# A change to a kernel

A Trainium2 kernel in raw Bass. Each change is traced through the code before it is run; then its result is given, and at the end why.

## The inputs

From the reference program:

~~~python
D_MODEL = 1024
BATCH = 1
SEQ = 2048
DEPTH = 2
DEC_BATCH = 8
DEC_SEQ = 1
PAST_LEN = 4096
PAGE_SIZE = 128
HEAD_DIM = 64
GROUP_W = D_MODEL // 4
CONV_W = GROUP_W
CONV_K = 3
RWKV_W = GROUP_W
RWKV_HEADS = RWKV_W // HEAD_DIM
LORA_W = 64
LORA_A = 64
RWKV_SHIFT_W = 3 * RWKV_W + LORA_W + LORA_A
MLA_HEADS = GROUP_W // HEAD_DIM
Q_RANK = 256
KV_RANK = 128
NOPE_DIM = 64
ROPE_DIM = 32
V_DIM = HEAD_DIM
MLA_W = MLA_HEADS * V_DIM
N_MEM = 256
MEM_HEADS = 4
MEM_W = MEM_HEADS * HEAD_DIM
D_MIX = CONV_W + RWKV_W + MLA_W + MEM_W
IN_SPLITS = (CONV_W, CONV_W, CONV_W, CONV_W, RWKV_SHIFT_W, RWKV_W, Q_RANK, KV_RANK, ROPE_DIM, MLA_W, MEM_W, MEM_W)
D_IN = 4 * CONV_W + RWKV_SHIFT_W + RWKV_W + Q_RANK + KV_RANK + ROPE_DIM + MLA_W + 2 * MEM_W
RWKV_SPLITS = (RWKV_W, RWKV_W, RWKV_W, LORA_W, LORA_A)
Q_BLOCK = 128
RMS_EPS = 1e-6
LNX_EPS = 64e-5
ROPE_BASE = 10000.0
DECAY_SCALE = 0.6065306597
MLA_SCALE = (NOPE_DIM + ROPE_DIM) ** -0.5
NEG_INF = -1e30
~~~

The reference program's inputs, by name, type and shape:

~~~text
x_prompt: float32 [1, 2048, 1024]
x_sample: float32 [8, 1, 1024]
cache_ckv: float32 [2, 320, 128, 128]
cache_krope: float32 [2, 320, 128, 32]
cache_mem_k: float32 [2, 8, 256, 4, 64]
cache_mem_v: float32 [2, 8, 256, 4, 64]
state_conv: float32 [2, 8, 2, 256]
state_rwkv_shift: float32 [2, 8, 896]
state_rwkv: float32 [2, 8, 4, 64, 64]
page_table: int32 [8, 32]
mem_prompt: float32 [1, 256, 1024]
pre_norm_g: float32 [2, 1024]
post_norm_g: float32 [2, 1024]
w_in: float32 [2, 1024, 3360]
w_out: float32 [2, 1024, 1024]
conv_w: float32 [2, 3, 256]
rwkv_mu: float32 [2, 896]
rwkv_w0: float32 [2, 256]
rwkv_w2: float32 [2, 64, 256]
rwkv_a0: float32 [2, 256]
rwkv_a2: float32 [2, 64, 256]
rwkv_k_k: float32 [2, 256]
rwkv_k_a: float32 [2, 256]
rwkv_r_k: float32 [2, 4, 64]
rwkv_lnx_g: float32 [2, 256]
rwkv_lnx_b: float32 [2, 256]
mla_q_norm_g: float32 [2, 256]
mla_w_uq: float32 [2, 256, 384]
mla_kv_norm_g: float32 [2, 128]
mla_w_uk: float32 [2, 128, 4, 64]
mla_w_uv: float32 [2, 128, 4, 64]
mem_norm_g: float32 [2, 1024]
w_mem_k: float32 [2, 1024, 256]
w_mem_v: float32 [2, 1024, 256]
~~~

## The kernel

This version passes the check below. Parts that the changes do not touch are left out, as marked.

~~~python
from contextlib import ExitStack
import concourse.bass as bass
import numpy as np
from concourse import mybir
F32 = mybir.dt.float32
BF16 = mybir.dt.bfloat16
I32 = mybir.dt.int32
ALU = mybir.AluOpType
ACT = mybir.ActivationFunctionType
AX = mybir.AxisListType.X
MULT, ADD, SUB, POW, MAX, MIN = ALU.mult, ALU.add, ALU.subtract, ALU.pow, ALU.max, ALU.min
P = 128
D = 1024
KD = D // P
L = 2
S = 2048
NS = 8
T = 256
NB = S // T
# ... lines 20 to 22 left out
NH = 4
PAST, PAGE, NPHYS = 4096, 128, 320
NPG = PAST // PAGE
R, RD, NOPE = 128, 32, 64
# ... lines 27 to 34 left out
GROUPS = [("wlal", 1792, 128), ("k", 1280, 256), ("r", 1024, 256), ("v", 1536, 256), ("ckv", 2432, 192),
          ("qd", 2176, 256), ("mq", 2848, 256), ("cx", 512, 256), ("cc", 256, 256), ("cb", 0, 256),
          ("cg", 768, 256), ("rg", 1920, 256), ("ag", 2592, 256), ("mg", 3104, 256)]
NG = len(GROUPS)
TILES = [(g, i, 128 * i, min(128, w - 128 * i)) for g, (_, _, w) in enumerate(GROUPS) for i in range((w + 127) // 128)]
NTILES = len(TILES)
BY_ACT = {"wlal", "k", "r", "v", "ckv", "qd", "mq", "cx"}
ACT_TILES = [t for t, x in enumerate(TILES) if GROUPS[x[0]][0] in BY_ACT]
LAST = [max(t for t, x in enumerate(TILES) if x[0] == g) for g in range(NG)]
DVE_TILES = [t for t, x in enumerate(TILES) if GROUPS[x[0]][0] not in BY_ACT]
OUT_ORDER = [0, 1, 4, 5, 6, 7, 2, 3]
PAIRS = [t for t, x in enumerate(TILES) if t < 17 and x[1] == 0 and GROUPS[x[0]][2] == 256]
NPAIR = len(PAIRS)
# ... lines 48 to 66 left out
def loads_of_slot(g):
    return 16 * sum(2 if GROUPS[q][1] == 0 else 1 for q in range(g % 2, g + 1, 2))
# ... lines 69 to 96 left out
class Block:
    def __init__(self, l, block, m=None, e=None):
        self.m, self.e = m, e
        self.l, self.block, self.prompt = l, block, block is not None
        self.px = l * IT + block + 1 if self.prompt else l * IT
        self.ot = l * IT + (block if self.prompt else NB)
        if self.prompt:
            self.it, self.ip, self.tok, self.n, self.tiles = l * NB + block, l * NB + block, block * T, T, 2
        else:
            self.n, self.tiles = NS, 1
        self.ns = NS if block == 0 else 0
        self.unit = l * NS + block - 1 if block else None
        self.steps = 0
        self.turns = self.prompt and block + 1 < NB
        self.last = self.prompt and block + 1 == NB
        self.bank = 0 if self.last else 4
        self.fast = bool(block)
        self.fp = l * (NB - 1) + block - 1 if self.fast else None
class Sig:
    def __init__(self, ctx, nc, name, n, base=0):
        self.h, self.n, self.base = ctx.enter_context(nc.semaphore(name)), n, base
    def at(self, it, k):
        return it * self.n + (k + self.base)
def build_program(nc, a):
    ctx = ExitStack()
    with ctx:
        def sb(name, shape, dt=F32):
            return ctx.enter_context(nc.sbuf_tensor(name, shape, dt))
        begun = []
        def sig(name, n, base=0):
            s = Sig(ctx, nc, name, n, base)
            if base:
                begun.append(s)
# ... lines 130 to 138 stand in the diff
        pr = sb("pr", [P, 7, T + 1])
        halo = sb("halo", [P, 7])
# ... lines 141 to 156 left out
        postg = sb("postg", [P, D])
        cs = sb("cs", [NOPE + RD, 2, T])
        xin = sb("xin", [P, 2, D])
# ... lines 160 to 185 left out
        PP = [ctx.enter_context(nc.psum_tensor(f"bank{i}", [P, 512], F32)) for i in range(8)]
        tsum = wout[:, :, :].rearrange("p a (b k t) -> p (a b) k t", b=2, k=KD // 2)
# ... lines 188 to 214 left out
        PTe = [[whole(t) for t in (T1, T2, T3, eP)],
               [pr[:, 2 * i:2 * i + 2, 1:1 + T].rearrange("p a (b q) -> p a b q", b=2) for i in range(3)] + [whole(Ls)]]
# ... lines 217 to 219 left out
        shn = Q96f[0:NS, 0:896]
        cvn = qr[0:2 * NS, 0, :]
# ... lines 222 to 228 stand in the diff
        pieces = [Gf[:, 0:1024], Gf[:, 1024:2048], KRf, Sm[:, :, :].rearrange("p a k -> p (a k)")]
        krg = OO[:, :, :].rearrange("p a t -> p (a t)")
# ... lines 231 to 238 left out
        woutq = [wout[:, 0, :], wout[:, 1, :], flat4(PT), flat4(XX)]
        woutd = [wout[:, 0, :], wout[:, 1, :]] + [winf[:, i * D:(i + 1) * D] for i in range(4)] \
            + [kv[:, 6144 + i * D:6144 + (i + 1) * D] for i in range(2)]
# ... lines 242 to 245 left out
        def small(o, k, rows=slice(0, P)):
            return kv[rows, 7680 + o:7680 + o + k * NS].rearrange("p (k b) -> p k b", b=NS)
# ... lines 248 to 257 left out
        def K(name, n=None, m=P):
            w = dict(CONSTS)[name] if n is None else n
# ... lines 260 to 265 left out
        mgram = K("mgram").rearrange("p (a q) -> p a q", a=3)
        mlev = K("mlev").rearrange("p (a q) -> p a q", a=6)
# ... lines 268 to 274 stand in the diff
        s_mw = sig("memory_weights_loaded", 32)
        s_vt = sig("vectors_transposed", 1)
# ... lines 277 to 279 left out
        s_mem = {n: sig("mem_" + n, c, int(n == "out")) for n, c in dict(ss=2, xn=2, tp=2, hT=1, kv=2, kvr=1, kt=1, out=64, pw=2, pr=2).items()}
# ... lines 281 to 294 left out
        s_wi = [sig(f"w_in_loaded{i}", loads_of_slot(NG - 2 + i)) for i in range(2)]
        s_pj = sig("projected", NTILES, base=1)
        s_pa = sig("projection_read", NTILES)
# ... lines 298 to 304 stand in the diff
        s_sac = sig("sample_scalar_steps_done", max(SAC.values()))
        s_spo = sig("sample_roots_done", 3)
        s_sbk = sig("sample_banks_read", 5)
        s_scs = sig("sample_rope_loaded", 48)
# ... lines 309 to 317 stand in the diff
        s_sqd = sig("squares_summed", 3)
        s_bor = sig("bonus_read", 1)
# ... lines 320 to 324 left out
        s_kc = sig("rotary_columns_copied", 1)
# ... lines 326 to 374 left out
        s_wou = sig("w_out_used", KD, base=1)
# ... lines 376 to 401 left out
        s_dxe = sig("decode_exponentials", 1)
# ... lines 403 to 409 stand in the diff
        def sample_rows(l):
            return xres[l, S:S + NS, :] if l else a["x_sample"][:, 0, :]
        blk = ctx.enter_context(nc.Block())
        def prompt_loop(eng, body, l):
            for m in range(NB // 2):
                for e in range(2):
                    body(Block(l, m * 2 + e, m, e), m, e)
# ... lines 417 to 435 left out
        def _(sp):
            for s in begun:
                sp.sem_inc(s.h, 1)
            sp.dma_start(cst[:, :], a["cst"]).then_inc(s_const.h, 16)
            sp.dma_start(fmask[:, :], a["fm"]).then_inc(s_const.h, 16)
            sp.wait_ge(s_const.h, 32)
            def memory_loads(l):
                sl = bass.ds(l, 1)
                sp.wait_ge(s_pj.h, s_pj.at(l * NB, 0))
                sp.dma_start(memx, a["mem_prompt"][0].rearrange("(t p) d -> p t d", p=P)).then_inc(s_mtl.h, 16)
                def rows(name, src):
                    n = dict(VECS)[name]
                    sp.dma_start(vecrow[VOFF[name]:VOFF[name] + n, :], src.rearrange("a (n p) -> (a n) p", p=P)).then_inc(s_lvl.h, 16)
                sp.wait_ge(s_vr.h, s_vr.at(l, 0))
                rows("pre", a["pre_norm_g"][sl, :])
                rows("conv", a["conv_w"][sl].rearrange("a k c -> a (k c)"))
                rows("mu", a["rwkv_mu"][sl, :])
                rows("w0", a["rwkv_w0"][sl, :])
                rows("a0", a["rwkv_a0"][sl, :])
                rows("kk", a["rwkv_k_k"][sl, :])
                rows("ka", a["rwkv_k_a"][sl, :])
                rows("rk", a["rwkv_r_k"][sl].rearrange("a h d -> a (h d)"))
                rows("lg", a["rwkv_lnx_g"][sl, :])
                rows("lb", a["rwkv_lnx_b"][sl, :])
                rows("qn", a["mla_q_norm_g"][sl, :])
                rows("kn", a["mla_kv_norm_g"][sl, :])
                rows("mn", a["mem_norm_g"][sl, :])
                wm = kv[:, 0:4096].rearrange("p (k n) -> p k n", k=KD)
# ... lines 464 to 469 left out
            for l in range(L):
                sl = bass.ds(l, 1)
                count = [0]
                def put(dst, src):
                    sp.dma_start(dst, src).then_inc(s_lw.h, 16)
# ... lines 475 to 478 left out
                def load_x(px, tok):
                    sp.wait_ge(s_xn.h, s_xn.at(px, 0))
                    if px == l * IT + 2:
                        sp.sem_inc(s_x.h, 16)
# ... lines 483 to 489 stand in the diff
                for p in (0, RD, NOPE):
                    sp.dma_start(scs[p:p + RD, :, :], csd[:, :, S:S + NS].rearrange("c p t -> p c t")).then_inc(s_scs.h, 16)
                put(postg[:, :], a["post_norm_g"][sl, :].broadcast_to([P, D]))
# ... lines 493 to 502 left out
                def block(B):
                    rope_rows(B)
                    for g in range(2 if B.block else 0, NG):
# ... lines 506 to 517 stand in the diff
                    for p in (0, NOPE):
                        sp.dma_start(cs[p:p + RD, :, 0:n], csd[:, :, bass.ds(tok, n)].rearrange("c p t -> p c t")).then_inc(s_cs.h, 16)
                def store_rows(ot, tok):
                    sp.wait_ge(s_of.h, s_of.at(ot, 1))
                    o = xres[l + 1:l + 2, bass.ds(tok, T), :].rearrange("a (t p) d -> p (a t) d", p=P)
                    sp.dma_start(o, xin[:, :, :]).then_inc(s_od.h, 16)
                def memory_rows(u, it):
                    sp.wait_ge(s_lvr.h, s_lvr.at(it, 1))
                    b = u % NS
                    sp.dma_start(dmk[:, :, :], a["cache_mem_k"][sl, b].rearrange("a (t p) h d -> p (a t) (h d)", p=P)).then_inc(s_dml.h, 16)
# ... lines 528 to 533 stand in the diff
                        sp.wait_ge(s_pj.h, s_pj.at(ip, LAST[g - 2] + 1))
# ... lines 535 to 541 stand in the diff
                        sp.wait_ge(s_wou.h, s_wou.at(it, 0))
                    elif i < 4 and last:
                        sp.wait_ge(s_pj.h, s_pj.at(ip, 25))
# ... lines 545 to 552 left out
                def prompt_block(B, m, e):
                    block(B)
                    if B.block + 1 < NB:
# ... lines 556 to 558 left out
                    if B.block + 1 < NB:
# ... lines 560 to 562 left out
                    if B.turns:
# ... lines 564 to 566 left out
                    sp.dma_start(xin[:, :, :], prompt_rows(l, B.tok)).then_inc(s_xl.h, 16)
                    for i in range(6, KD):
# ... lines 569 to 595 left out
                B = Block(l, None)
                if l + 1 < L:
# ... lines 598 to 606 left out
                sp.dma_start(xin[0:NS, 0, :], sample_rows(l)).then_inc(s_xl.h, 16)
            sp.wait_ge(s_od.h, L * IT * s_od.n + 1)
            sp.wait_ge(s_state.h, L * s_state.n + 1)
            sp.wait_ge(s_sts.h, L * s_sts.n)
            sp.wait_ge(s_co.h, L * NB * s_co.n + 1)
            sp.wait_ge(s_sco.h, L * s_sco.n)
            sp.wait_ge(s_mem["out"].h, L * s_mem["out"].n + 1)
        @blk.tensor
        def _(pe):
            def mm(out, lhsT, rhs, start=True, stop=True):
                return pe.matmul(out, lhsT, rhs, start=start, stop=stop, skip_group_check=True)
# ... lines 618 to 622 left out
            def turn_memory(l):
                for j in range(2):
                    pe.wait_ge(s_mem["xn"].h, s_mem["xn"].at(l, j + 1))
                    for dt in range(KD):
# ... lines 627 to 629 left out
            def turn_x(px, j, k=1, bank=6):
# ... lines 631 to 633 left out
                for dt in range(KD):
# ... lines 635 to 638 left out
            def tile(B, t, k0=0, k1=KD):
                g, i, c, f = TILES[t]
                bank = tile_bank(t)
                if k0 == 0:
                    if i == 0:
                        pe.wait_ge(s_wi[g % 2].h, s_wi[g % 2].at(B.ip, loads_of_slot(g)))
                    if f == 64:
                        pe.wait_ge(s_kc.h, s_kc.at(B.ip, 1))
                    if B.fast and t in (7, 8):
                        pe.wait_ge(s_pp.h, s_pp.at(B.fp, 2))
                    elif B.fast and t in (17, 18):
                        pe.wait_ge(s_pp.h, s_pp.at(B.fp, NPAIR))
# ... lines 651 to 661 left out
                        pe.wait_ge(s_pa.h, s_pa.at(B.ip, t - 1))
                if f == 64:
# ... lines 664 to 688 stand in the diff
                elif i in (2, 3, 5):
                    pe.wait_ge(s_pp.h, s_pp.at(B.fp, {2: 1, 3: 3, 5: 4}[i]))
                elif i == 4:
# ... lines 692 to 711 stand in the diff
                    pe.wait_ge(s_sbk.h, s_sbk.at(B.l, B.block))
                if B.fast:
# ... lines 714 to 737 left out
            def rest(B, n):
# ... lines 739 to 773 left out
                    else:
                        tile(B, 19 + (s - 34) // 8, (s - 34) % 8, (s - 34) % 8 + 1)
# ... lines 776 to 782 stand in the diff
                                  pr[r0:r0 + 64, 6, 1:1 + B.n])
                last.then_inc(s_lo.h, 1)
# ... lines 785 to 794 left out
            def rwkv_chunks(B):
                ip = B.ip
                if B.fast:
                    pe.wait_ge(s_pp.h, s_pp.at(B.fp, 6))
# ... lines 799 to 802 left out
                def natural(j):
# ... lines 804 to 806 left out
                    for p in range(2):
                        for i, src in enumerate((pr[:, 4 + p, 1 + j * P:1 + (j + 1) * P], Kt[:, p, j * P:(j + 1) * P],
                                                 Bp[:, p, j * P:(j + 1) * P])):
                            tr(PP[4 + p][:, i * P:(i + 1) * P], src, P)
# ... lines 811 to 822 left out
                def grams(j):
                    for p in range(2):
                        for col, src in ((0, Bp), (P, Kt)):
                            for c in range(2):
                                for h in range(2):
                                    last = mm(PP[2 * j + h][half(c), p * T + col:p * T + col + P], src[half(h), p, tok(j, c)],
# ... lines 829 to 1222 left out
            pe.wait_ge(s_const.h, 32)
            for l in range(L):
# ... lines 1225 to 1228 left out
                pe.wait_ge(s_mem["hT"].h, s_mem["hT"].at(l, 1))
# ... lines 1230 to 1282 left out
        def _(v):
# ... lines 1284 to 1294 left out
            def normalise_memory(l):
                for j in range(2):
                    v.wait_ge(s_mem["ss"].h, s_mem["ss"].at(l, j + 1))
                    last = v.tensor_scalar(st[:, 4 + j:5 + j], st[:, j:j + 1], 1.0 / D, EPS, MULT, ADD)
                    inverse_roots(s_mem["pw"], s_mem["pr"], last, l, j + 1)
# ... lines 1300 to 1302 left out
            def take_memory(l):
# ... lines 1304 to 1306 left out
                last.then_inc(s_mem["hT"].h, 1)
            def seen_tiles(B, k):
                v.wait_ge(s_pa.h, s_pa.at(B.ip, k))
            def token_sums(B):
                h = [[hT[:, a * 4:(a + 1) * 4, j * P:(j + 1) * P] for j in range(2)] for a in range(2)]
                v.wait_ge(s_hT.h, s_hT.at(B.px + 1, 2))
                v.wait_ge(s_wou.h, s_wou.at(B.ot, 6))
                v.tensor_tensor(tsum[:, 0], h[0][1], h[0][0], SUB)
                v.tensor_tensor(tsum[:, 2], h[1][1], h[0][1], SUB)
                drain()
                v.tensor_tensor(tsum[:, 1], h[1][1], tsum[:, 0], SUB)
                drain()
                v.tensor_tensor(tsum[:, 3], h[1][0], tsum[:, 1], SUB).then_inc(s_tc.h, 1)
            def take_pair(B, i, dst):
                t = PAIRS[i]
                X, Y = (PP[tile_bank(t + a)][:, :].rearrange("p (q t) -> p q t", q=4) for a in range(2))
                v.wait_ge(s_p1.h, s_p1.at(B.fp, i + 1))
                v.tensor_tensor(dst[:, 0, :].rearrange("p (a t) -> p a t", a=2), X[:, 1:3, :],
                                first[i % 2].unsqueeze(1).broadcast_to([P, 2, P]), ADD)
                drain()
                v.wait_ge(s_pj.h, s_pj.at(B.ip, t + 2))
                v.tensor_tensor(partial, Y[:, 0:2, :], dst[:, 0, P:T].unsqueeze(1).broadcast_to([P, 2, P]), ADD)
                drain()
                v.tensor_tensor(dst[:, 0, P:T], Y[:, 2, :], partial[:, 0, :], ADD)
                v.tensor_tensor(dst[:, 1, 0:P], Y[:, 3, :], partial[:, 1, :], ADD)
                v.tensor_tensor(dst[:, 1, P:T], Y[:, 0, :], partial[:, 1, :], ADD).then_inc(s_pp.h, 1)
                drain()
            def shift(B, a0, a1, seen):
                n = B.n
                if B.fast and a1 - a0 == 2:
                    take_pair(B, seen // 2 - 1, pr[:, a0:a1, 1:1 + n])
                else:
                    seen_tiles(B, seen)
                cur = pr[:, a0:a1, 1:1 + n]
                d = T3[:, 0:a1 - a0, 0:n]
                v.tensor_copy(halo[:, a0:a1], pr[:, a0:a1, n:n + 1].rearrange("p a o -> p (a o)"))
                v.tensor_tensor(d, pr[:, a0:a1, 0:n], cur, SUB)
# ... lines 1344 to 1347 left out
                v.tensor_copy(pr[:, a0:a1, 0:1], halo[:, a0:a1].unsqueeze(2)).then_inc(s_shift.h, 1)
                drain()
            def rwkv_prepare(B):
                it, n = B.it, B.n
                kx, rx, vx = (pr[:, i:i + 2, 1:1 + n] for i in (2, 0, 4))
# ... lines 1353 to 1362 left out
                    decode_memory_scores(B.unit)
                shift(B, 4, 6, 7)
# ... lines 1365 to 1371 stand in the diff
                for p in range(2):
                    v.tensor_tensor_scan(Ls[:, p, :], K("scan"), sw[:, p, :], 0.0, MULT, ADD)
                drain()
                v.tensor_tensor(T3[:, :, :], Ls[:, :, :], sw[:, :, :], SUB).then_inc(s_sg.h, 1)
                if B.fast:
# ... lines 1377 to 1393 left out
                if B.fast:
# ... lines 1395 to 1416 left out
                if B.fast:
# ... lines 1418 to 1426 left out
            def bonus(B):
                n = B.n
                v.wait_ge(s_sqd.h, s_sqd.at(B.it, 3))
                v.tensor_tensor(bon[:, :, 0:n], halves(3, n), pr[:, 4:6, 1:1 + n], MULT).then_inc(s_bor.h, 1)
# ... lines 1431 to 1437 left out
            def convolution_input(B):
                if not B.fast:
# ... lines 1440 to 1474 left out
            def rwkv_chunks(B):
# ... lines 1476 to 1480 left out
                for j in range(2):
# ... lines 1482 to 1496 left out
                    for c in range(2):
                        Q, X = slice(64 * c, 64 * c + 64), slice(64 - 64 * c, 128 - 64 * c)
# ... lines 1499 to 1501 left out
                    v.tensor_tensor(xi, K("id64").unsqueeze(1).broadcast_to([P, 2 * NH, 64]), xi, SUB).then_inc(s_grr.h, 1)
# ... lines 1503 to 1506 left out
                for lev in range(5):
# ... lines 1508 to 1514 left out
                    for j in range(2):
# ... lines 1516 to 1521 left out
                        v.tensor_tensor(XI[j][:, 0, 2:4, :], XI[j][:, 0, 2:4, :], d, SUB).then_inc(s_xxr.h, 1)
                    drain()
                for j in range(2):
                    for c in range(2):
                        Q = slice(64 * c, 64 * c + 64)
# ... lines 1527 to 1648 left out
            def sample_latents(B):
# ... lines 1650 to 1679 left out
                src = PP[1][:, 0:32].rearrange("p (h b) -> p b h", h=NH)
# ... lines 1681 to 1746 left out
            def sample_states(l, steps):
# ... lines 1748 to 1750 left out
                for i in steps:
                    spread(l, i)
                    v.wait_ge(s_spe.h, s_spe.at(l, SPE["spread"] + i))
                    for q in range(2):
                        rows = PP[q][:, :].rearrange("p (a j) -> p a j", j=64)
# ... lines 1756 to 1821 left out
            def decode_shift(n):
# ... lines 1823 to 1830 left out
                v.tensor_tensor(sd[:, 40:48].rearrange("p (t h) -> p t h", t=2), sd[:, 64:72].rearrange("p (t h) -> p t h", t=2),
                                PP[7][:, 404:408].unsqueeze(1).broadcast_to([P, 2, NH]), SUB).then_inc(s_dm2.h, 1)
# ... lines 1833 to 1846 left out
            def sample_memory(l):
                v.reciprocal(msum[:, :, :, :].rearrange("p b a h -> p (b a h)"), msum[:, :, :, :].rearrange("p b a h -> p (b a h)"))
                drain()
                for h in range(2):
                    H = slice(64 * h, 64 * h + 64)
# ... lines 1852 to 1865 left out
            v.wait_ge(s_const.h, 32)
# ... lines 1867 to 1946 left out
        def _(act):
            ctx.enter_context(nc.allow_non_contiguous_dma(reason="rows of small states"))
            act.wait_ge(s_const.h, 32)
            for l in range(L):
                sl, sn = bass.ds(l, 1), bass.ds(l + 1, 1)
                def memory_squares(l):
                    act.wait_ge(s_mtl.h, s_mtl.at(l, 16))
                    for j in range(2):
                        act.activation(junk[:, j * D:(j + 1) * D], memx[:, j, :], ACT.Square, accum_out=st[:, j:j + 1]).then_inc(s_mem["ss"].h, 1)
# ... lines 1956 to 1965 left out
                def sum_squares(px, tiles=2, out=flat3(OO)):
# ... lines 1967 to 1970 left out
                    for j in range(tiles):
                        if j:
                            act.drain()
                        act.activation(out[:, 0:D], rows_of(px)[:, j, :], ACT.Square, accum_out=st[:, j:j + 1]).then_inc(s_ss.h, 2 // tiles)
# ... lines 1975 to 1980 left out
                def take_h(px, j, cols, k=1, bank=6):
                    act.wait_ge(s_xt.h, s_xt.at(px, j + k))
                    w = cols.stop - cols.start
                    for dt in range(KD):
                        last = act.mul(hT[:, dt, cols], PP[bank + dt // 4][:, (dt % 4) * P:(dt % 4) * P + w], V("pre", dt))
# ... lines 1986 to 1988 left out
                def take_tile(B, t, o):
                    f = TILES[t][3]
                    bank = tile_bank(t)
                    act.wait_ge(s_pj.h, s_pj.at(B.ip, t + 1))
                    if f == 64:
                        if B.ns:
# ... lines 1995 to 2001 left out
                    if B.ns:
                        act.activation(sproj[0:f, t, :], PP[bank][0:f, T:T + NS], ACT.Copy)
                    tiles = {7: 7, 17: 9}.get(t, 1) if B.fast else 1
                    act.activation(o, PP[bank][0:o.shape[0], 0:T], ACT.Copy).then_inc(s_pa.h, tiles)
                def copy_first(B, i):
                    act.wait_ge(s_px.h, s_px.at(B.fp, i + 1))
                    if i >= 2:
                        act.wait_ge(s_pp.h, s_pp.at(B.fp, i - 1))
                    act.activation(first[i % 2], PP[tile_bank(PAIRS[i])][:, 0:P], ACT.Copy).then_inc(s_p1.h, 1)
                def begin(B):
                    it, n, w = B.it, B.n, min(B.n, P)
                    dst = {"wlal": pr[:, 6:7], "k": pr[:, 2:4], "r": pr[:, 0:2], "v": pr[:, 4:6], "qd": qd,
                           "mq": mq, "cx": cxs}
                    def take(name):
                        for t, (g, i, c, f) in enumerate(TILES):
                            if GROUPS[g][0] != name:
                                continue
                            if B.fast and t in PAIRS:
                                copy_first(B, PAIRS.index(t))
# ... lines 2021 to 2032 left out
                    def halves(bank, m, parts=P):
# ... lines 2034 to 2040 stand in the diff
                    take("k")
# ... lines 2042 to 2047 left out
                    for p in range(2):
                        act.activation(sw[:, p, 0:n], halves(4, n)[:, p, :], ACT.Tanh, bias=nvec[:, p:p + 1], scale=0.5)
                        last = act.activation(aa[:, p, 0:n], halves(5, n)[:, p, :], ACT.Tanh, bias=nvec[:, 2 + p:3 + p], scale=0.5)
                    last.then_inc(s_lor.h, 1)
# ... lines 2052 to 2106 left out
                def finish(B):
                    it, w = B.ot, min(B.n, P)
                    act.wait_ge(s_wou.h, s_wou.at(it, KD))
# ... lines 2110 to 2114 left out
                    if not B.prompt:
                        act.wait_ge(s_of.h, s_of.at(it, 1))
                        act.dma_start(xres[sn, S:S + NS, :].rearrange("a p d -> p (a d)"), xin[0:NS, 0, :]).then_inc(s_od.h, 16)
# ... lines 2118 to 2122 left out
                def block(B, m, e):
# ... lines 2124 to 2134 left out
                    def queries(i):
                        act.wait_ge(s_qp.h, s_qp.at(B.it, i + 1))
                        H = slice(2 * i, 2 * i + 2)
# ... lines 2138 to 2140 left out
                        act.activation(Q96[NOPE:NOPE + RD, H, :], x[NOPE + RD:P], ACT.Copy).then_inc(s_qpr.h, 1)
# ... lines 2142 to 2153 left out
                    def gate(x, g):
                        act.drain()
                        act.activation(g[:, :, :], x, ACT.Tanh, scale=0.5).then_inc(s_ge.h, 1)
# ... lines 2157 to 2176 left out
                    for out, src in ((a["ckv"], ckvN), (a["krope"], kro[:, :, :])):
                        act.dma_start(out[sl, bass.ds(B.tok, T), :].rearrange("a (t p) c -> p (a t) c", p=P), src).then_inc(s_co.h, 16)
# ... lines 2179 to 2252 left out
                    if B.turns:
# ... lines 2254 to 2271 left out
                def sample_gates():
                    act.wait_ge(s_sdv.h, s_sdv.at(l, SDV["shifted"]))
                    act.activation(sge, sproj[:, 19:27, :], ACT.Tanh, scale=0.5)
                    act.activation(spr[0:64, 6, :], spr[0:64, 6, :], ACT.Tanh).then_inc(s_sac.h, 1)
                    act.wait_ge(s_spe.h, s_spe.at(l, SPE["lora"]))
                    for p in range(2):
                        c = slice(p * NS, (p + 1) * NS)
                        act.activation(ssw[:, p, :], PP[0][:, c], ACT.Tanh, bias=nvec[:, p:p + 1], scale=0.5)
                        last = act.activation(saa[:, p, :], PP[1][:, c], ACT.Tanh, bias=nvec[:, 2 + p:3 + p], scale=0.5)
# ... lines 2281 to 2284 left out
                act.mul(nvec[:, 0:2], V("w0", 0, 2), 0.5)
                act.mul(nvec[:, 2:4], V("a0", 0, 2), 0.5)
# ... lines 2287 to 2293 stand in the diff
                sum_squares(px + 1, 2, junk)
                act.wait_ge(s_xt.h, s_xt.at(px, 2))
# ... lines 2296 to 2304 left out
                if l + 1 < L:
                    memory_squares(l + 1)
                finish(Block(l, None))
        @blk.gpsimd
        def _(pool):
# ... lines 2310 to 2312 left out
            pool.wait_ge(s_const.h, 32)
# ... lines 2314 to 2327 left out
            def x_roots(px, tiles=2):
                k = 2 // tiles
                for j in range(tiles):
# ... lines 2331 to 2333 left out
                    pool.tensor_scalar(st[:, 4 + j:5 + j], st[:, 4 + j:5 + j], 1.0 / D, EPS, MULT, ADD)
# ... lines 2335 to 2340 left out
            for l in range(L):
                def memory_roots(l):
                    for j in range(2):
                        root(s_mem["pw"], s_mem["pr"], l, j + 1, st[:, 4 + j:5 + j])
# ... lines 2345 to 2354 left out
                def gather(b, q):
                    dst, cache, g = (pieces[q], "cache_ckv", 16) if q < 4 else (krg, "cache_krope", 4)
# ... lines 2357 to 2384 stand in the diff
                        x_roots(B.px + 1)
                    pool.wait_ge(s_y.h, s_y.at(B.ip, 4))
                    for q in range(3):
                        gather(B.block, q)
# ... lines 2389 to 2396 stand in the diff
                        pool.tensor_tensor(sinv, sinv, mhalf[:, :].unsqueeze(2).broadcast_to([P, 2, NS]), POW).then_inc(s_spo.h, 1)
                    out_roots(B)
                prompt_loop(lambda: pool, block, l)
                if l + 1 < L:
                    memory_roots(l + 1)
                out_roots(Block(l, None))
    return nc
_OUTS = [("xres", (L + 1, S + T, D)), ("ckv", (L, S + NS, R)), ("krope", (L, S + NS, RD)),
         ("mem_k", (L, NM, 256)), ("mem_v", (L, NM, 256)), ("conv_p", (L, 2, 256)), ("conv_s", (L, NS, 2, 256)),
         ("shift_p", (L, 896)), ("shift_s", (L, NS, 896)), ("st_p", (L, NH, HD, HD)), ("st_s", (L, NS, NH, HD, HD))]
def kernel(**inputs):
# ... lines 2408 to 2413 left out
    arrays["cs"] = rope_tables()
    q, c = np.arange(P)[:, None], np.arange(P)[None, :]
    arrays["fm"] = np.where(c <= q, 0.0, NEG).astype(ml_dtypes.bfloat16)
    args = {k: nc.dram_tensor(f"in_{k}", x.shape, mybir.dt.from_np(x.dtype), kind="ExternalInput").ap()
# ... lines 2418 to 2423 stand in the diff
    return (g["xres"][L, :S][None], g["xres"][L, S:S + NS][:, None],
            g["ckv"][:, :S][:, None], g["ckv"][:, S:][:, :, None],
            g["krope"][:, :S][:, None], g["krope"][:, S:][:, :, None],
            g["mem_k"].reshape(L, 1, NM, NH, HD), g["mem_v"].reshape(L, 1, NM, NH, HD),
            g["conv_p"][:, None], g["conv_s"], g["shift_p"][:, None], g["shift_s"],
            g["st_p"][:, None], g["st_s"])
~~~

## The check

Each version is built for the chip and then run in the instruction-level simulator with its race detector on. The run must end, and the outputs must be finite and agree with the reference within bounds. A version can fail by a data race, a semaphore race, a deadlock, NaN or inf, wrong values, a read of memory that it has not written, or a refusal by the build. The simulator fills memory that was never written with NaN and refuses most reads of bytes that still belong to an earlier tile.

## Change 1, to the kernel above

~~~diff
--- before.py
+++ after.py
@@ -130,9 +130,8 @@
             return s
         cst = sb("cst", [P, NCONST])
         fmask = sb("fmask", [P, P], BF16)
-        win = sb("win", [P, 2, KD, 256])
+        win = sb("win", [P, 2, 7 * KD // 2 * P])
         wout = sb("wout", [P, 2, D])
-        wsum = sb("wsum", [P, 2, 3, KD // 2, P])
         hT = sb("hT", [P, KD, T + NS])
         sproj = sb("sproj", [P, NTILES, NS])
         mix = sb("mix", [P, 8, T])
@@ -222,7 +221,9 @@
         memx = hT[:, :, :].rearrange("p k t -> p (k t)")[:, 0:2 * D].rearrange("p (j d) -> p j d", j=2)
         xfirst = kv[:, 4096:6144].rearrange("p (j d) -> p j d", j=2)
         memT = kv[:, 8192:10240].rearrange("p (k n) -> p k n", k=KD)
-        winf = win[:, :, :, :].rearrange("p s k n -> p (s k n)")
+        winf = win[:, :, :].rearrange("p s n -> p (s n)")
+        win2 = [win[:, s, 0:KD * 256].rearrange("p (k n) -> p k n", k=KD) for s in range(2)]
+        win7 = [win[:, s, :].rearrange("p (m k n) -> p m k n", m=7, k=KD // 2) for s in range(2)]
         Gf = G[:, :, :, :].rearrange("p h a t -> p (h a t)")
         KRf = KR[:, :, :, :, :].rearrange("p a j k t -> p (a j k t)")
         XXf = XX[:, :, :, :].rearrange("p h a t -> p (h a t)")
@@ -268,7 +269,6 @@
         def bc(ap, shape):
             return ap.broadcast_to(shape)
         s_const = sig("const_loaded", 0)
-        s_xfill = sig("row_tile_filled", 0)
         s_lvl = sig("layer_vectors_loaded", 16 * len(VECS))
         s_lw = sig("layer_weights_loaded", 16 * 9)
         s_mtl = sig("memory_tokens_loaded", 16)
@@ -298,7 +298,9 @@
         s_px = sig("pair_first_bank_done", NPAIR)
         s_p1 = sig("pair_first_product_copied", NPAIR)
         s_pp = sig("pair_read", NPAIR)
-        s_ws = sig("weight_sums_ready", 4 * NPAIR)
+        s_ws = sig("weight_sums_ready", NPAIR)
+        s_wst = [sig(f"weight_sums_stored{i}", 0) for i in range(2)]
+        s_wy = [sig(f"pair_second_weights_loaded{i}", 16 * sum(p[0] % 2 == i for p in map(TILES.__getitem__, PAIRS))) for i in range(2)]
         s_tc = sig("token_sums_ready", 1)
         s_spe = sig("sample_products_done", max(SPE.values()))
         s_sdv = sig("sample_vector_steps_done", max(SDV.values()))
@@ -309,9 +311,8 @@
         s_sco = sig("sample_latents_written", 32)
         s_cv = sig("convolution_input_ready", 1)
         s_shift = sig("token_shift_done", 4)
-        s_th = sig("tanh_ready", 1)
         s_lo = sig("lora_done", 1)
-        s_lor = sig("lora_read", 1)
+        s_lor = sig("lora_scalar_steps_done", 2)
         s_sg = sig("decay_summed", 1)
         s_dec = sig("decay_factors_ready", 1)
         s_sq = sig("squares_ready", 3)
@@ -403,7 +404,15 @@
         s_dv = sig("decode_values_done", 1)
         s_dvc = sig("decode_values_copied", 1)
         s_dvt = sig("decode_values_joined", 1)
-        xres, csd = a["xres"], a["cs"]
+        xres, csd, wfast = a["xres"], a["cs"], a["wfast"]
+        def pair_of(g):
+            return PAIRS.index(LAST[g] - 1) if LAST[g] - 1 in PAIRS else None
+        def turn_of_slot(i):
+            return sum(TILES[PAIRS[q]][0] % 2 == TILES[PAIRS[i]][0] % 2 for q in range(i + 1))
+        STORED = [32 * sum(TILES[t][0] % 2 == s for t in PAIRS) for s in range(2)]
+        REPACKED = 16 * NPAIR
+        def stored(l, s, n):
+            return l * (STORED[s] + REPACKED) + n
         def prompt_rows(l, tok):
             rows = xres[l, tok:tok + T, :] if l else a["x_prompt"][0, tok:tok + T, :]
             return rows.rearrange("(t p) d -> p t d", p=P)
@@ -483,7 +492,7 @@
                     sp.dma_start(xin[:, :, :], prompt_rows(l, tok)).then_inc(s_x.h, 16)
                 sp.wait_ge(s_xn.h, s_xn.at(l * IT, 0))
                 if l == 0:
-                    sp.dma_start(xin[NS:P, 0, :], a["x_prompt"][0, 0:P - NS, :]).then_inc(s_xfill.h, 16)
+                    sp.dma_start(xin[NS:P, 0, :], a["x_prompt"][0, 0:P - NS, :]).then_inc(s_const.h, 16)
                     sp.dma_start(xin[0:NS, 0, :], sample_rows(l)).then_inc(s_x.h, 16)
                 else:
                     sp.sem_inc(s_x.h, 16)
@@ -506,12 +515,31 @@
                         if g == 3 and B.block:
                             store_rows(B.ot - 1, B.tok - T)
                         if g == 11:
+                            if not B.block:
+                                for s in range(2):
+                                    sp.wait_ge(s_wst[s].h, stored(l, s, STORED[s]))
                             out_weights(B.ot, B.ip, 0)
                             out_weights(B.ot, B.ip, 1)
                         if g == 6 and B.turns:
                             sp.wait_ge(s_od.h, s_od.at(B.ot, 0))
                             load_x(B.px + 1, B.tok + T)
+                        if not B.block and g >= 2 and pair_of(g - 2) is not None:
+                            store_sums(pair_of(g - 2))
                         in_weights(B.ip, g)
+                        if not B.block and g in (11, 12):
+                            for i in {11: (0, 1, 2, 3), 12: (4, 5, 6)}[g]:
+                                repack(i)
+                def store_sums(i):
+                    s = TILES[PAIRS[i]][0] % 2
+                    sp.wait_ge(s_ws.h, s_ws.at(l, i + 1))
+                    sp.dma_start(wfast[l, i, :, 4 * 512:7 * 512], win[:, s, 4 * 512:7 * 512]).then_inc(s_wst[s].h, 16)
+                    sp.dma_start(wfast[l, i, :, 2 * 512:3 * 512], wout[:, s, 0:512]).then_inc(s_wst[s].h, 16)
+                def repack(i):
+                    c = GROUPS[TILES[PAIRS[i]][0]][1]
+                    rows = a["w_in"][l, :, c:c + P].rearrange("(k p) n -> p k n", p=P)
+                    sp.dma_start(wfast[l, i, :, 0:2 * 512].rearrange("p (k n) -> p k n", n=P), rows).then_inc(s_wst[0].h, 16)
+                    rows = a["w_in"][l, D // 2:D, c + P:c + 2 * P].rearrange("(k p) n -> p k n", p=P)
+                    sp.dma_start(wfast[l, i, :, 3 * 512:4 * 512].rearrange("p (k n) -> p k n", n=P), rows).then_inc(s_wst[1].h, 16)
                 def rope_rows(B):
                     tok, n = B.tok, B.n
                     sp.wait_ge(s_kvd.h, s_kvd.at(B.it, 0))
@@ -528,6 +556,10 @@
                     sp.dma_start(dmv[:, :, :], a["cache_mem_v"][sl, b].rearrange("a (t p) h d -> p (a t) (h d)", p=P)).then_inc(s_dml.h, 16)
                 def in_weights(ip, g):
                     _, c0, w = GROUPS[g]
+                    i = pair_of(g)
+                    if ip % NB and i is not None:
+                        pair_weights(ip, g, i)
+                        return
                     if g < 2:
                         sp.wait_ge(s_pj.h, s_pj.at(ip - 1, LAST[NG - 2 + g] + 1) if ip % NB else s_pj.at(ip, 0))
                     else:
@@ -535,7 +567,23 @@
                     w = 160 if GROUPS[g][0] == "ckv" else w
                     src = a["w_in"][sl, :, c0:c0 + w].rearrange("a (k p) n -> p (a k) n", p=P)
                     for k0, k1 in ([(0, KD)] if c0 else [(1, KD), (0, 1)]):
-                        sp.dma_start(win[:, g % 2, k0:k1, 0:w], src[:, k0:k1, :]).then_inc(s_wi[g % 2].h, 16)
+                        sp.dma_start(win2[g % 2][:, k0:k1, 0:w], src[:, k0:k1, :]).then_inc(s_wi[g % 2].h, 16)
+                def pair_weights(ip, g, i):
+                    s, fp = g % 2, l * (NB - 1) + ip % NB - 1
+                    before = pair_of(g - 2) if g >= 2 else None
+                    if i == 0:
+                        for q in range(2):
+                            sp.wait_ge(s_wst[q].h, stored(l, q, STORED[q] + REPACKED))
+                    if g < 2:
+                        sp.wait_ge(s_pj.h, s_pj.at(ip - 1, LAST[NG - 2 + g] + 1))
+                    elif before is None:
+                        sp.wait_ge(s_pj.h, s_pj.at(ip, LAST[g - 2] + 1))
+                    else:
+                        sp.wait_ge(s_px.h, s_px.at(fp, before + 1))
+                    sp.dma_start(win[:, s, 0:3 * 512], wfast[l, i, :, 0:3 * 512]).then_inc(s_wi[s].h, 16)
+                    if before is not None:
+                        sp.wait_ge(s_pj.h, s_pj.at(ip, LAST[g - 2] + 1))
+                    sp.dma_start(win[:, s, 3 * 512:7 * 512], wfast[l, i, :, 3 * 512:7 * 512]).then_inc(s_wy[s].h, 16)
                 def out_weights(it, ip, i):
                     last = ip % NB == NB - 1
                     if i < 2:
@@ -664,25 +712,23 @@
                     for k in range(KD):
                         for j in range(2):
                             n = P + j * B.ns
-                            last = mm(PP[bank][64 * j:64 * j + 64, 0:n], win[:, g % 2, k, c:c + 64], hT[:, k, j * P:j * P + n], k == 0, k == KD - 1)
+                            last = mm(PP[bank][64 * j:64 * j + 64, 0:n], win2[g % 2][:, k, c:c + 64], hT[:, k, j * P:j * P + n], k == 0, k == KD - 1)
                     last.then_inc(s_pj.h, 1)
                     return
                 for k in range(k0, k1):
-                    last = mm(PP[bank][0:f, 0:T + B.ns], win[:, g % 2, k, c:c + f], hT[:, k, 0:T + B.ns], k == 0, k == KD - 1)
+                    last = mm(PP[bank][0:f, 0:T + B.ns], win2[g % 2][:, k, c:c + f], hT[:, k, 0:T + B.ns], k == 0, k == KD - 1)
                 if k1 == KD:
                     last.then_inc(s_pj.h, 1)
             def pair(B, i):
                 t = PAIRS[i]
                 g = TILES[t][0]
-                w, x, s = win[:, g % 2], hT, wsum[:, (B.fp * NPAIR + i) % 2]
-                halfK = KD // 2
+                w, halfK = win7[g % 2], KD // 2
                 X, Y = tile_bank(t), tile_bank(t + 1)
                 def product(bank, q, weights, tokens):
                     for k in range(halfK):
                         last = mm(PP[bank][:, q * P:(q + 1) * P], weights[:, k, :], tokens[:, k, :], k == 0, k == halfK - 1)
                     return last
-                A = [[w[:, a * halfK:(a + 1) * halfK, f * P:(f + 1) * P] for a in range(2)] for f in range(2)]
-                H = [[x[:, a * halfK:(a + 1) * halfK, j * P:(j + 1) * P] for j in range(2)] for a in range(2)]
+                H = [[hT[:, a * halfK:(a + 1) * halfK, j * P:(j + 1) * P] for j in range(2)] for a in range(2)]
                 pe.wait_ge(s_wi[g % 2].h, s_wi[g % 2].at(B.ip, loads_of_slot(g)))
                 if i == 1:
                     pe.wait_ge(s_pa.h, s_pa.at(B.ip, 1))
@@ -692,20 +738,17 @@
                     pe.wait_ge(s_pa.h, s_pa.at(B.ip, 9))
                 elif i == 6:
                     pe.wait_ge(s_rw.h, s_rw.at(B.it, 1))
-                n = B.fp * NPAIR + i
-                product(X, 0, A[0][0], H[0][0])
-                product(X, 1, A[0][1], H[1][0])
+                product(X, 0, w[:, 0], H[0][0])
+                product(X, 1, w[:, 1], H[1][0])
                 if i == 0:
                     pe.wait_ge(s_tc.h, s_tc.at(B.fp, 1))
-                pe.wait_ge(s_ws.h, 4 * n + 2)
-                product(X, 2, s[:, 0], tsum[:, 1]).then_inc(s_px.h, 1)
+                product(X, 2, w[:, 2], tsum[:, 1]).then_inc(s_px.h, 1)
                 decode(B.unit, t)
-                product(Y, 3, A[1][1], tsum[:, 3])
-                product(Y, 0, A[1][0], tsum[:, 0])
-                pe.wait_ge(s_ws.h, 4 * n + 3)
-                product(Y, 1, s[:, 1], tsum[:, 2])
-                pe.wait_ge(s_ws.h, 4 * n + 4)
-                product(Y, 2, s[:, 2], H[1][1]).then_inc(s_pj.h, 2)
+                pe.wait_ge(s_wy[g % 2].h, s_wy[g % 2].at(B.fp, 16 * turn_of_slot(i)))
+                product(Y, 3, w[:, 3], tsum[:, 3])
+                product(Y, 0, w[:, 4], tsum[:, 0])
+                product(Y, 1, w[:, 5], tsum[:, 2])
+                product(Y, 2, w[:, 6], H[1][1]).then_inc(s_pj.h, 2)
                 decode(B.unit, t + 1)
             def project(B):
                 if 1 <= B.block <= 5:
@@ -776,7 +819,7 @@
                 B.steps += n
             def lora(B):
                 pe.wait_ge(s_of.h, s_of.at(B.ot, 0))
-                pe.wait_ge(s_th.h, s_th.at(B.it, 1))
+                pe.wait_ge(s_lor.h, s_lor.at(B.it, 1))
                 for r0, bank in ((0, 4), (64, 5)):
                     for p in range(2):
                         last = mm(halves(bank, B.n)[:, p, :], w2a2[r0:r0 + 64, p * P:(p + 1) * P],
@@ -1365,7 +1408,7 @@
                 if B.block:
                     decode_max(B.unit)
                     decode_shift(B.unit)
-                v.wait_ge(s_lor.h, s_lor.at(it, 1))
+                v.wait_ge(s_lor.h, s_lor.at(it, 2))
                 v.tensor_scalar(s_, s_, 0.5, 0.5, MULT, ADD)
                 v.tensor_scalar(a_, a_, 0.5, 0.5, MULT, ADD)
                 drain()
@@ -2034,7 +2077,7 @@
                         return PP[bank][0:parts, :].rearrange("p (a t) -> p a t", a=2)[:, :, 0:m]
                     def tanh():
                         act.wait_ge(s_shift.h, s_shift.at(it, 1))
-                        act.activation(pr[0:64, 6, 1:1 + n], pr[0:64, 6, 1:1 + n], ACT.Tanh).then_inc(s_th.h, 1)
+                        act.activation(pr[0:64, 6, 1:1 + n], pr[0:64, 6, 1:1 + n], ACT.Tanh).then_inc(s_lor.h, 1)
                     take("wlal")
                     if not B.block:
                         tanh()
@@ -2287,7 +2330,7 @@
                 act.drain()
                 px = l * IT
                 act.wait_ge(s_mem["tp"].h, s_mem["tp"].at(l, 2))
-                act.wait_ge(s_xfill.h, 16)
+                act.wait_ge(s_const.h, 48)
                 sum_squares(px, 1, junk)
                 normalise(px, 0, 2)
                 act.wait_ge(s_xn.h, s_xn.at(px, 2))
@@ -2357,28 +2400,29 @@
                     pool.indirect_dma_start(dst, None, a[cache].rearrange("l n (g k) r -> (l n g) (k r)", g=g),
                                             bass.IndirectOffsetOnAxis(ap=idc[:, q, b:b + 1], axis=0)).then_inc(s_dg[q].h, 16)
                 def weight_sums(B, i):
-                    g, n = TILES[PAIRS[i]][0], B.fp * NPAIR + i
-                    w, s, q = win[:, g % 2], wsum[:, n % 2], 4
-                    A = [[w[:, a * q:(a + 1) * q, f * P:(f + 1) * P] for a in range(2)] for f in range(2)]
-                    pool.wait_ge(s_wi[g % 2].h, s_wi[g % 2].at(B.ip, loads_of_slot(g)))
-                    if i >= 2:
-                        pool.wait_ge(s_pj.h, s_pj.at(B.ip, PAIRS[i - 2] + 2))
+                    g = TILES[PAIRS[i]][0]
+                    s, q, n = g % 2, KD // 2, turn_of_slot(i)
+                    A = [[win2[s][:, a * q:(a + 1) * q, f * P:(f + 1) * P] for a in range(2)] for f in range(2)]
+                    second = wout[:, s, 0:512].rearrange("p (k n) -> p k n", k=q)
+                    pool.wait_ge(s_wi[s].h, s_wi[s].at(B.ip, loads_of_slot(g)))
+                    if n == 1:
+                        pool.wait_ge(s_pj.h, s_pj.at(B.ip, 0))
                     else:
-                        pool.wait_ge(s_pj.h, s_pj.at(B.ip - 1, 17))
-                    pool.tensor_tensor(A[1][0], A[1][0], A[1][1], ADD).then_inc(s_ws.h, 1)
+                        pool.wait_ge(s_wst[s].h, stored(l, s, 32 * (n - 1)))
+                    pool.tensor_tensor(win7[s][:, 4], A[1][0], A[1][1], ADD)
                     pool.drain()
-                    pool.tensor_tensor(s[:, 0], A[1][0], A[0][0], SUB).then_inc(s_ws.h, 1)
+                    pool.tensor_tensor(second, win7[s][:, 4], A[0][0], SUB)
                     pool.drain()
-                    pool.tensor_tensor(s[:, 1], A[1][1], s[:, 0], SUB).then_inc(s_ws.h, 1)
-                    pool.tensor_tensor(s[:, 2], A[0][1], s[:, 0], SUB).then_inc(s_ws.h, 1)
+                    pool.tensor_tensor(win7[s][:, 5], A[1][1], second, SUB)
+                    pool.tensor_tensor(win7[s][:, 6], A[0][1], second, SUB).then_inc(s_ws.h, 1)
                 def block(B, m, e):
-                    if B.fast:
-                        weight_sums(B, 1)
-                        weight_sums(B, 2)
+                    if not B.block:
+                        for i in range(3):
+                            weight_sums(B, i)
                     pool.wait_ge(s_wi[0].h, s_wi[0].at(B.ip, loads_of_slot(4)))
-                    pool.tensor_copy(win[:, 0, :, 160:176], win[:, 0, :, 144:160])
-                    pool.tensor_copy(win[:, 0, :, 176:192], win[:, 0, :, 128:144]).then_inc(s_kc.h, 1)
-                    if B.fast:
+                    pool.tensor_copy(win2[0][:, :, 160:176], win2[0][:, :, 144:160])
+                    pool.tensor_copy(win2[0][:, :, 176:192], win2[0][:, :, 128:144]).then_inc(s_kc.h, 1)
+                    if not B.block:
                         for i in range(3, NPAIR):
                             weight_sums(B, i)
                     if B.turns:
@@ -2389,8 +2433,6 @@
                     pool.wait_ge(s_mo.h, s_mo.at(B.ip, 1))
                     gather(B.block, 3)
                     gather(B.block, 4)
-                    if B.turns:
-                        weight_sums(Block(l, B.block + 1), 0)
                     step = {0: SDV["roots"], 1: SDV["key_roots"], 4: SDV["variance"]}
                     if B.block in step:
                         pool.wait_ge(s_sdv.h, s_sdv.at(l, step[B.block]))
@@ -2418,6 +2460,7 @@
             for k, x in arrays.items()}
     for k, shape in _OUTS:
         args[k] = nc.dram_tensor(f"out_{k}", shape, F32, kind="ExternalOutput").ap()
+    args["wfast"] = nc.dram_tensor("wfast", (L, NPAIR, P, 7 * KD // 2 * P), F32, kind="Internal").ap()
     build_program(nc, args)
     r = run_bass_kernel_spmd(nc, [{f"in_{k}": x for k, x in arrays.items()}], core_ids=[0])
     g = {k: r.results[0][f"out_{k}"] for k, _ in _OUTS}
~~~

### Trace

**Step 1. The hunks.**
1. `win` goes from `[P,2,8,256]` to `[P,2,3584]`; `wsum` goes.
2. `winf` is flattened anew; views `win2` (first 2048 of a slot) and `win7` (seven blocks of 512) are added.
3. `s_xfill` goes, and its DMA now counts on `s_const`.
4. `s_ws` counts 7 per layer; `s_wst[2]` and `s_wy[2]` are new.
5. `s_th` folds into `s_lor`, now 2 per block.
6. Helpers `pair_of`, `turn_of_slot`, `STORED`, `REPACKED`, `stored` are added.
7. SP gains `store_sums`, `repack` and `pair_weights`.
8. PE: `tile` reads `win2`; `pair` reads `win7` and waits on `s_wy`.
9. PE, DVE and ACT take the new `s_lor` numbers; ACT waits `s_const` 48.
10. Pool computes the sums in block 0 only, into `win7` 4 to 6 and `wout`.
11. DRAM scratch `wfast` `(2,7,128,3584)`.

**Step 2. Space.** `win` was 16384 bytes per partition and `wsum` 12288, together 28672. The new `win` is 2·3584·4 = 28672. SBUF does not grow. Semaphores: two removed, four added, net two more. The Trainium skill gives 256 per core; the full declaration list is left out, so that total cannot be formed.

**Step 3. Tables.** `PAIRS` = 1, 3, 5, 9, 11, 13, 15, in groups 1, 2, 3, 5, 6, 7, 8, so slots 1, 0, 1, 1, 0, 1, 0. `turn_of_slot` gives 1, 1, 2, 3, 2, 4, 3. `STORED` = [96, 128], `REPACKED` = 112. `pair_of(4)` looks up 7, which is not in `PAIRS`: None. `pair_of(9)` looks up 17: None. `s_wy` has n = 48 and 64, matching 16·3 and 16·4.

**Step 4. Are the seven blocks the right weights?** The old products were A00, A01, s0, A11, A10+A11, s1, s2. `repack` writes columns c to c+127 for k 0 to 7 into blocks 0 and 1 (A00, A01), and rows 512 to 1023 of the second 128 columns into block 3 (A11). `store_sums` writes `wout[:, s, 0:512]` to block 2 and `win` 2048:3584 to blocks 4 to 6. Pool forms sum, sum−A00, A11−second and A01−second, the old algebra. `pair` uses blocks 0 to 6 with the same tokens. All seven blocks of every pair are written, so no NaN remains in `wfast`.

**Step 5. Pool in block 0.** Pair 0: `s_wi[1]` ≥ 16, then `s_pj.at(ip,0)`. Its drains separate sum from `second`, and `second` from its readers. The last two operations write different blocks; only the last increments `s_ws`. Each Q7 core runs its shares in order, so the last completion on all cores follows the third operation. Pair 2 (slot 1, turn 2) waits `s_wst[1]` ≥ 32, both stores of pair 0. Pair 5, turn 4, waits 96. When each wait is made only the preceding turns' stores can have been issued, because the next store waits for `s_ws`. Those counts are exact totals, which matters because DMAs sharing a semaphore may fill it out of order.

**Step 6. Can SP overwrite weights Pool still reads?** At g = 3, `store_sums(0)` waits `s_ws` ≥ 1 before `in_weights(ip,3)`; g = 4 waits 2, g = 5 waits 3, g = 7 to 10 wait 4 to 7. Each slot reload follows its sums. The loads touch 0:2048 while the stores read 2048:3584, so they do not overlap.

**Step 7. Cycle between SP, Pool and PE?** Pool's `s_kc` copy now follows pairs 0 to 2, needing groups 1, 2, 3, all loaded before group 4. PE's tile 8 waits `s_kc`; SP reaches group 6 only after tile 8, but nothing Pool needs before the copy comes from group 6. Pairs 3 to 6 need groups 5 to 8, each freed by PE tiles that need only earlier groups. The printed `x_roots` comes after pair 6; the fast blocks previously had that same order. No cycle appears in the printed lines.

**Step 8. Who else holds `wout`?** In block 0, SP waits `stored(l,s,STORED[s])` before `out_weights(...,0)`, so stores finish first. `tsum` is written after `s_wou.at(B.ot,6)`, which needs those weights. At layer 1, can Pool write while layer 0's last projection reads? `s_pj.at(8,0)` alone would not settle that, but Pool passes `out_roots(Block(l, None))` at the end of the previous layer; by its name it follows that layer's last projection, though its body is left out.

**Step 9. `winf` boundaries moved.** `woutd` takes 0:4096 in four pieces. Pieces 2 and 3 use 0:2048, slot 0, after count 25, when group 12 is read. Pieces 4 and 5 now cover the rest of slot 0 and the first 512 of slot 1. They formerly lay in slot 1 wholly, whose last reader is group 13, so their wait (left out) must already cover count 27. The earlier slot 0 pairs are over by then.

**Step 10. `pair_weights`.** Block 1, i = 0: SP waits both `s_wst` at STORED + 112, so every DRAM write has landed before the first read, then the previous block's count 27. Pair 2: `s_px` ≥ 1 means X products 0 to 2 of pair 0 are complete (TensorE finishes in order), so 0:1536 is free; `s_pj` ≥ 3 frees 1536:3584. Pair 1 follows group 0: count 1. Pair 4 follows group 4: count 9. Pair 6, the last, uses `s_px` ≥ 5 then count 13. Group 10 waits 17. PE takes Y only after `s_wy`: pair 5 in slot 1 waits 64. Each count has at most one load of `pair_weights` outstanding. SP waits no later for PE than before, so `decode` between X and Y gains no new dependency.

**Step 11. Merged semaphores.** SP issues the third `s_const` DMA after waiting 32 itself, so a wait for 32 is met only by the first two; 48 is the whole. For `s_lor`, both increments are ACT's: tanh first, the second after PE's `lora`, which waits for the first. DVE waits 2, the last. A left-out use of `s_lor` at 1 cannot be excluded.

**Step 12. Layer 1.** `stored(1,0,32)` = 240 and `stored(1,1,32)` = 272 include layer 0's repacks, which SP had waited for. `s_ws.at(1,1)` = 8. The repacks follow the stored waits at g = 11. Consistent.

**Step 13. Verdict.** No fault was found. The riskiest access is the `wfast` read in `pair_weights`, closed by `sp.wait_ge(s_wst[q].h, stored(l, q, STORED[q] + REPACKED))`. Remaining doubt is the semaphore total and left-out aliases of `wout` or uses of `s_lor`. The forecast is a pass.

Verdict before the run: it passes the check (chance of passing: 82 in 100).

### Result

The version passed the check. It also gave the right result on a Trainium2 chip.

## Why change 1 passed

A near version failed with a semaphore race:

~~~text
SemaphoreRace: SP (I-163) waits for semaphore $141 weight_sums_stored0 >= 96, which can be met by SP (I-151) (incremented it to 80), SP (I-152) (incremented it to 96) and also by SP (I-157) (incremented it to 128), SP (I-159) (incremented it to 144): on hardware the wait may pass after either.
~~~

From that version to this one:

~~~diff
--- before.py
+++ after.py
@@ -527,6 +527,6 @@
                             store_sums(pair_of(g - 2))
                         in_weights(B.ip, g)
-                        if not B.block and g in (10, 11, 12):
-                            for i in {10: (0, 1, 2), 11: (3, 4), 12: (5, 6)}[g]:
+                        if not B.block and g in (11, 12):
+                            for i in {11: (0, 1, 2, 3), 12: (4, 5, 6)}[g]:
                                 repack(i)
                 def store_sums(i):
~~~

The easiest place to break is the counting of `s_wst`, because two kinds of DMA increment the same pair of semaphores. Each `store_sums` adds 32 to its slot's semaphore. Each `repack` adds 16 to both. Before `wout` is overwritten, SP waits `stored(l, s, STORED[s])`, which in layer 0 is 96 for slot 0 and 128 for slot 1. Those totals prove the stores complete only if every repack's increment is ordered after the wait or after the stores' own increments.

The line that keeps this right is `if not B.block and g in (11, 12):`. At g = 11 the waits stand ahead of `out_weights` and `in_weights`, and the first `repack` comes after both.

The near version issued repacks 0, 1 and 2 at g = 10. Its message shows `weight_sums_stored0 >= 96` met by increments to 80 and 96, likely the two stores of pair 6, or by increments to 128 and 144, likely early repacks. The rule comes from the message, and the Trainium skill's DMA page agrees: two DMAs in flight on one semaphore can fill a count before the earlier one has landed. `out_weights` could then be issued while a store is still in flight. That consequence on a chip was not run.

The later wait, `STORED[q] + REPACKED`, is the exact total of 208 or 240 in layer 0, so nothing else can meet it.

The trace in hindsight. The forecast was right. Step 12 decided it, with "The repacks follow the stored waits at g = 11", but it closed in a phrase and did not say that a repack issued earlier could meet the wait for 96. Step 5 gave the sharing rule for Pool's waits only. Step 13 put the greatest risk at the `wfast` read, whose wait is an exact total, rather than at the g = 11 wait.

Step 8 rested on the left-out body of `out_roots`, step 9 on a left-out wait, and step 11 left open unseen uses of `s_lor`. The build accepted the semaphore total, and the simulator reported no race on those aliases. The chip's right result was a separate run.

To carry over. When a change makes two kinds of DMA increment one semaphore, check that the increments of the later kind are ordered after each wait for a partial total, or after the increments which that wait counts, not merely that the final totals agree.
